# A change to a kernel

A Trainium2 kernel in Tile for eight cores. Each change is traced through the code before it is run; then its result is given, and at the end why.

## The inputs

From the reference program:

~~~python
D_MODEL = 2048
BATCH = 1
SEQ = 256
DEPTH = 2
HEAD_DIM = 128
N_HEADS = D_MODEL // HEAD_DIM
H_DIFF = N_HEADS // 4
H_FOX = (N_HEADS - H_DIFF) // 2
H_DIL = N_HEADS - H_FOX - H_DIFF
DIFF_QK_DIM = HEAD_DIM // 2
DIFF_V_DIM = HEAD_DIM
DIL_PATTERNS = ((128, 1), (512, 4), (2048, 16))
Q_BLOCK = 128
NUM_BUCKETS = 32
MAX_DISTANCE = 2048
D_FF = 4 * D_MODEL
N_MOD = 6
RMS_EPS = 1e-6
FOX_QKV = 3 * H_FOX * HEAD_DIM
DIL_QKV = 3 * H_DIL * HEAD_DIM
DIFF_QK = 4 * H_DIFF * DIFF_QK_DIM
DIFF_V = H_DIFF * DIFF_V_DIM
P_IN = FOX_QKV + H_FOX + DIL_QKV + DIFF_QK + DIFF_V
SPLIT_IDX = [FOX_QKV, FOX_QKV + H_FOX, FOX_QKV + H_FOX + DIL_QKV, FOX_QKV + H_FOX + DIL_QKV + DIFF_QK]
kernel_name = "hybrid_fox_dilated_diff_adaln"
_drawn_inputs = setup_float32
def setup_float32(seed: int = 0) -> dict:
    key = jax.random.key(0)
    ks = jax.random.split(key, 18)
    f32 = jnp.float32
    nrm = lambda k, shape, s: jax.random.normal(k, shape, f32) * s
    return {
        "x": nrm(ks[0], (BATCH, SEQ, D_MODEL), 1.0),
        "c": nrm(ks[1], (BATCH, D_MODEL), 1.0),
        "w_ada": nrm(ks[2], (DEPTH, D_MODEL, N_MOD * D_MODEL), 0.5 * D_MODEL ** -0.5),
        "b_ada": nrm(ks[3], (DEPTH, N_MOD * D_MODEL), 0.02),
        "norm1_g": 1.0 + nrm(ks[4], (DEPTH, D_MODEL), 0.05),
        "w_in": nrm(ks[5], (DEPTH, D_MODEL, P_IN), D_MODEL ** -0.5),
        "b_forget": 2.0 + nrm(ks[6], (DEPTH, H_FOX), 0.5),
        "lambda_q1": nrm(ks[7], (DEPTH, DIFF_QK_DIM), 0.1),
        "lambda_k1": nrm(ks[8], (DEPTH, DIFF_QK_DIM), 0.1),
        "lambda_q2": nrm(ks[9], (DEPTH, DIFF_QK_DIM), 0.1),
        "lambda_k2": nrm(ks[10], (DEPTH, DIFF_QK_DIM), 0.1),
        "diff_subln_g": 1.0 + nrm(ks[11], (DEPTH, DIFF_V_DIM), 0.05),
        "w_out": nrm(ks[12], (DEPTH, D_MODEL, D_MODEL), D_MODEL ** -0.5),
        "norm2_g": 1.0 + nrm(ks[13], (DEPTH, D_MODEL), 0.05),
        "w_mlp1": nrm(ks[14], (DEPTH, D_MODEL, D_FF), D_MODEL ** -0.5),
        "w_mlp2": nrm(ks[15], (DEPTH, D_FF, D_MODEL), D_FF ** -0.5),
        "rel_table": nrm(ks[16], (NUM_BUCKETS, H_DIL + H_DIFF), 0.5),
        "final_norm_g": 1.0 + nrm(ks[17], (D_MODEL,), 0.05),
    }
def setup_float32(seed=0):
    import zlib
    import numpy as np
    out = dict(_drawn_inputs(seed))
    spreads = {}
    factors = {'lambda_q1': 3.587,
     'lambda_k1': 5.643,
     'lambda_q2': 8.0,
     'lambda_k2': 7.144,
     'diff_subln_g': 4.45}
    for name, (base, spread) in spreads.items():
        noise = np.random.default_rng([zlib.crc32(name.encode()), seed]).standard_normal(out[name].shape)
        drawn = base * np.exp(spread * noise) if base else spread * noise
        out[name] = __import__('jax').numpy.asarray(drawn.astype(out[name].dtype))
    for name, factor in factors.items():
        out[name] = (out[name] * factor).astype(out[name].dtype)
    return out
def setup_inputs():
    return {k: jnp.asarray(v).astype(jnp.bfloat16) for k, v in setup_float32(0).items()}
~~~

## The kernel

This version passes the check below. Parts that the changes do not touch are left out, as marked.

~~~python
import math
import numpy as np
import ml_dtypes
import concourse.bass as bass
from concourse import mybir
BF = mybir.dt.bfloat16
F32 = mybir.dt.float32
ALU = mybir.AluOpType
ACT = mybir.ActivationFunctionType
AX = mybir.AxisListType
GROUPS = [list(range(8))]
D = 2048
EPS = 1e-6
NEG = -1.0e30
LAM_INIT = [0.8 - 0.6 * math.exp(-0.3 * l) for l in range(2)]
def input_shard_spec():
    m = ("core_a", "core_b", "hbm")
    return {
        "x": (None, None, m),
        "norm1_g": (None, m),
        "norm2_g": (None, m),
        "final_norm_g": (m,),
        "w_out": (None, None, m),
        "w_mlp1": (None, None, m),
        "w_mlp2": (None, m, None),
    }
def _bucket(dist):
    n = np.maximum(dist, 0)
    nf = np.maximum(n, 1).astype(np.float32)
    large = 16 + (np.log(nf / np.float32(16)) / np.float32(math.log(128.0)) * np.float32(16)).astype(np.int32)
    return np.where(n < 16, n, np.minimum(large, 31))
def _onehot():
    dist = np.arange(384) - 127
    e = np.zeros((35, 384), np.float32)
    ok = dist >= 0
    b = _bucket(dist)
    for j in range(384):
        if ok[j]:
            e[b[j], j] = 1.0
    c = ok * ((dist <= 128).astype(int) + (dist % 4 == 0) + (dist % 16 == 0))
    lc = np.where(c > 0, np.log(np.maximum(c, 1)), NEG)
    hi = lc.astype(ml_dtypes.bfloat16)
    lo = np.where(c > 0, lc - hi.astype(np.float64), 0.0)
    e[32] = hi.astype(np.float32)
    e[33] = lo
    e[34] = np.where(ok, 0.0, NEG)
    return np.ascontiguousarray(e[:, ::-1]).astype(ml_dtypes.bfloat16)
def _core_table():
    t = np.zeros((8, 128, 40), np.float32)
    for r in range(8):
        fox, dil, diff = r < 3, 3 <= r < 6, r >= 6
        if diff:
            t[r, :64, 0] = 64 ** -0.5
            t[r, 64:, 1] = 64 ** -0.5
            t[r, :, 2] = -0.5
            t[r, :, 3] = 1.0
        else:
            t[r, :, 0] = 128 ** -0.5
            t[r, :, 4] = 1.0
        for s in range(2):
            if fox:
                t[r, :, 5 + s * 6 + 2 * r + s] = 1.0
            else:
                t[r, :32, 17 + s * 10 + 2 * r - 6 + s] = 1.0
            if dil:
                t[r, 32:34, 17 + s * 10] = 1.0
            else:
                t[r, 34, 17 + s * 10] = 1.0
    return t
def kernel(tc, ins, outs):
    nc = tc.nc
    V, A, T, S = nc.vector, nc.scalar, nc.tensor, nc.sync
    ident_np = np.eye(128, dtype=np.float32)
    tri_np = np.triu(np.ones((128, 128), np.float32))
    pair = np.concatenate([ident_np, tri_np, ident_np[::-1]], axis=1).astype(ml_dtypes.bfloat16).view(np.float32)
    c_cst = nc.inline_tensor(
        np.concatenate([np.broadcast_to(pair, (8, 128, 192)), _core_table()], axis=2).copy(), name="c_cst"
    )
    c_hot = nc.inline_tensor(_onehot(), name="c_hot")
    loads = []
    depth = [4]
    def load(out, in_):
        d = S.dma_start(out, in_)
        if len(loads) >= depth[0]:
            tc.add_manual_dep(
                d.ins, loads[-depth[0]].ins.name,
                mybir.DependencyInfo(mybir.DependencyClass.Sync, mybir.DependencyReason.DATA),
                reason="bounded queue",
            )
        loads.append(d)
    with tc.sbuf_pool(name="sb", bufs=1) as P, tc.sbuf_pool(name="wk", bufs=2) as WK, tc.psum_pool(
        name="ps", bufs=1
    ) as PS:
        wout = {0: P.tile([128, 16, 256], BF, name="wout0", tag="wout")}
        for q in range(2):
            src = ins["w_out"][0].rearrange("(k p) n -> p k n", p=128)[:, 4 * q:4 * q + 4, :]
            load(wout[0][:, 4 * q:4 * q + 4, :], src)
        pid = S.partition_id()
        apid = A.partition_id()
        cst = P.tile([128, 232], F32, name="cst")
        hot = P.tile([35, 384], BF, name="hot")
        rows = P.tile([14, 256], BF, name="rows")
        rows2 = P.tile([5, 256], BF, name="rows2")
        crow = P.tile([16, 128], BF, name="crow")
        relx = P.tile([35, 10], BF, name="relx")
        bfg = P.tile([128, 12], BF, name="bfg")
        lamr = P.tile([1, 4, 128], BF, name="lamr")
        xin = P.tile([128, 2, 256], BF, name="xin")
        A.preload_act_table_set("natural_log_exp_and_others")
        V.memset(relx[:], 1.0)
        V.memset(rows2[:], 0.0)
        A.dma_start(crow[:], ins["c"][0, :].rearrange("(k p) -> k p", p=128))
        A.dma_start(relx[0:32, :], ins["rel_table"][:, :])
        A.dma_start(hot[:], c_hot[:, :])
        A.dma_start(cst[:], c_cst[bass.ds(apid, 1), :, :].rearrange("o p n -> (o p) n"))
        A.dma_start(rows[0:12, :], ins["b_ada"].rearrange("l (j n) -> (l j) n", n=D)[:, bass.ds(apid * 256, 256)])
        wf = P.tile([128, 2, 2, 6], BF, name="wf")
        for l in range(2):
            A.dma_start(
                wf[:, l], ins["w_in"][l, bass.ds(apid * 256, 256), 2304:2310].rearrange("(j p) n -> p j n", p=128)
            )
        G = nc.gpsimd
        G.dma_start(rows[12:14, :], ins["norm1_g"][:, :])
        G.dma_start(xin[:], ins["x"][0].rearrange("(h p) n -> p h n", p=128))
        G.dma_start(rows2[0:2, :], ins["norm2_g"][:, :])
        G.dma_start(rows2[2:3, :], ins["final_norm_g"].rearrange("(o n) -> o n", o=1))
        G.dma_start(rows2[3:5, 0:128], ins["diff_subln_g"][:, :])
        G.dma_start(bfg[:], ins["b_forget"].rearrange("l h -> (l h)").partition_broadcast(128))
        for i, n in enumerate(("lambda_q1", "lambda_k1", "lambda_q2", "lambda_k2")):
            G.dma_start(lamr[:, i, :], ins[n].rearrange("(o l) d -> o (l d)", o=1))
        cb = cst[:, 0:192].bitcast(BF)
        ident, tri, flip = cb[:, 0:128], cb[:, 128:256], cb[:, 256:384]
        tab = cst[:, 192:232]
        identf = P.tile([128, 128], F32, name="identf")
        trix = P.tile([128, 128], BF, name="trix")
        V.tensor_copy(identf[:], ident)
        V.tensor_scalar(trix[:], tri, 1.0, None, ALU.subtract)
        ones = P.tile([128, 128], F32, name="ones")
        onesb = P.tile([128, 128], BF, name="onesb")
        oned = P.tile([128, 128], BF, name="oned")
        epst = P.tile([128, 1], F32, name="epst")
        onet = P.tile([128, 1], F32, name="onet")
        V.memset(ones[:], 1.0)
        V.memset(onesb[:], 1.0)
        V.memset(oned[:], 1.0 / 128)
        V.memset(epst[:], EPS)
        V.memset(onet[:], 1.0)
        wada = {}
        def load_ada(l, j):
            w = P.tile([128, 16, 256], BF, name=f"wada{l}_{j}", tag="wada", bufs=4)
            src = ins["w_ada"][l].rearrange("(k p) n -> p k n", p=128)
            for q in range(4):
                load(w[:, 4 * q:4 * q + 4, :], src[:, 4 * q:4 * q + 4, bass.ds(pid * 256 + j * D, 256)])
            wada[l, j] = w
        r3 = S.snap((pid * 11) >> 5)
        r6 = S.snap((pid + 2) >> 3)
        why = "follows from the core index being in range(8)"
        def within(v, hi):
            return nc.s_assert_within(v, 0, hi, skip_runtime_bounds_check_because=why)
        r3 = within(r3, 2)
        r6 = within(r6, 1)
        qb = within(S.snap(pid * 256 + r3 * 1542 - r6 * 6), 4870)
        kb = within(S.snap(qb + 768 - r6 * 256), 5382)
        vb = within(S.snap(qb + 1536 - r6 * 512), 5894)
        win = {}
        def forget_columns(l):
            V.tensor_copy(
                win[l][:, :, 768:774].rearrange("p (r j) n -> p r j n", j=2),
                wfg[0][:, :, l * 12:(l + 1) * 12].rearrange("p r (j n) -> p r j n", j=2),
            )
        wfg = []
        def load_win(l, extra=()):
            w = P.tile([128, 16, 774], BF, name=f"win{l}", tag="win")
            src = ins["w_in"][l].rearrange("(k p) n -> p k n", p=128)
            n = 0
            for o, base in ((512, vb), (0, qb), (256, kb)):
                depth[0] = 3 if l == 1 and o != 512 else 4
                for q in range(4):
                    load(w[:, 4 * q:4 * q + 4, o:o + 256], src[:, 4 * q:4 * q + 4, bass.ds(base, 256)])
                    n += 1
                    if n in extra:
                        extra[n]()
            depth[0] = 4
            win[l] = w
        def load_wout(l):
            first = 2 if l == 0 else 0
            if l:
                wout[l] = P.tile([128, 16, 256], BF, name=f"wout{l}", tag="wout")
            src = ins["w_out"][l].rearrange("(k p) n -> p k n", p=128)
            for q in range(first, 4):
                load(wout[l][:, 4 * q:4 * q + 4, :], src[:, 4 * q:4 * q + 4, :])
        w1 = {}
        def load_w1(l):
            src = ins["w_mlp1"][l].rearrange("(k p) n -> p k n", p=128)
            for g in range(4):
                w = P.tile([128, 16, 256], BF, name=f"w1_{l}_{g}", tag=f"w1_{g}")
                depth[0] = 3 if g == 1 else 4
                for q in range(4):
                    load(w[:, 4 * q:4 * q + 4, :], src[:, 4 * q:4 * q + 4, g * 256:(g + 1) * 256])
                w1[l, g] = w
        w2 = {}
        def load_w2(l):
            src = ins["w_mlp2"][l].rearrange("(k p) n -> p k n", p=128)
            for g in range(4):
                w = P.tile([128, 8, 512], BF, name=f"w2_{l}_{g}", tag=f"w2_{g}")
                for q in range(4):
                    load(w[:, 2 * q:2 * q + 2, :], src[:, 2 * q:2 * q + 2, g * 512:(g + 1) * 512])
                w2[l, g] = w
        def mmt(name):
            return PS.tile([128, 512], F32, name=name, tag="mm", bufs=4)
        def att(name, dt=F32):
            return PS.tile([128, 512], dt, name=name, tag="sp", bufs=2)
        def tpt(name, dt=F32):
            return PS.tile([128, 512], dt, name=name, tag="small", bufs=2)
        def small(name, dt=F32):
            return PS.tile([128, 512], dt, name=name, tag="small", bufs=2)
        def exchange(dst, src, stream, **kw):
            with tc.collective(replica_groups=GROUPS, shared_outs=[dst[:]], sems=1, stream=stream) as cc:
                inc = cc.remote_dma_broadcast_einops(dst[:], src[:], remote_sem=cc.sems[0], **kw)
                cc.wait_inc(cc.sems[0], inc, acquire=[dst[:]])
        def gather(dst, src, stream):
            exchange(dst, src, stream, repeat="R p f -> S p R f")
        def alltoall(dst, src, stream):
            exchange(dst, src, stream, rearrange="R p S f -> S p R f")
        mods = {}
        mps, latest = {}, {}
        def mod(l, j, add=True):
            ps = small(f"mod{l}_{j}")
            w = wada[l, j]
            for cc in range(2):
                for k in range(16):
                    T.matmul(
                        ps[:, cc * 32:(cc + 1) * 32], w[:, k, cc * 128:(cc + 1) * 128],
                        cT[:, k:k + 1].to_broadcast([128, 32]), start=(k == 0), stop=(k == 15),
                    )
            mps[l, j] = ps
            if add:
                mod_add(l, j)
        def mod_dve(l, j):
            w = wada[l, j]
            accs = [WK.tile([128, 256], F32, name=f"macc{l}_{j}{i}", tag=f"macc{i}", bufs=1) for i in range(2)]
            for k in range(16):
                acc = accs[k % 2]
                if k < 2:
                    i = V.tensor_scalar(acc[:], w[:, k, :], cTf[:, k:k + 1], None, ALU.mult)
                else:
                    i = V.scalar_tensor_tensor(acc[:], w[:, k, :], cTf[:, k:k + 1], acc[:], ALU.mult, ALU.add)
                tc.add_manual_dep(
                    i.ins, latest["mm"].ins.name,
                    mybir.DependencyInfo(mybir.DependencyClass.Sync, mybir.DependencyReason.DATA),
                    reason="not ahead of the chain's work",
                )
                yield accs
        def mod_sum(l, j, accs):
            acc, parts = accs[0], WK.tile([128, 2, 256], BF, name=f"mparts{l}_{j}", tag="mparts", bufs=1)
            V.tensor_tensor(acc[:], acc[:], accs[1][:], ALU.add)
            V.tensor_copy(parts[:, 0, :], acc[:])
            V.tensor_tensor(parts[:, 1, :], acc[:], parts[:, 0, :], ALU.subtract)
            ps = small(f"mod{l}_{j}")
            for cc in range(2):
                for i in range(2):
                    T.matmul(
                        ps[:, cc * 32:(cc + 1) * 32], parts[:, i, cc * 128:(cc + 1) * 128], onesb[:, 0:32],
                        start=(i == 0), stop=(i == 1),
                    )
            mps[l, j] = ps
            mod_add(l, j)
        def steps(gen, n):
            for _ in range(n):
                x = next(gen)
            return x
        def mod_add(l, j):
            m = P.tile([128, 2], F32, name=f"mods{l}_{j}")
            V.tensor_tensor(
                m[:], mps[l, j][:, 0:64].rearrange("p (c n) -> p c n", c=2)[:, :, 0], vT[:, :, l * 6 + j], ALU.add
            )
            mods[l, j] = m
        def gain(l, j, row, name):
            g = P.tile([128, 2], F32, name=name)
            V.scalar_tensor_tensor(g[:], mods[l, j][:], 1.0, vT[:, :, row], ALU.add, ALU.mult)
            return g
        def c_vector():
            tp = att("tp_c", BF)
            T.transpose(tp[:, 0:16], crow[:], ident[0:16, 0:16])
            V.tensor_copy(cT[:], tp[:, 0:16])
            V.tensor_copy(cTf[:], tp[:, 0:16])
        def small_vectors():
            tp2 = att("tp_r", BF)
            for cc in range(2):
                T.transpose(tp2[:, cc * 32:cc * 32 + 14], rows[:, cc * 128:(cc + 1) * 128], ident[0:14, 0:14])
            V.tensor_copy(vT[:, :, 0:14], tp2[:, 0:64].rearrange("p (c n) -> p c n", c=2)[:, :, 0:14])
        def more_vectors():
            tp2 = att("tp_r2", BF)
            for cc in range(2):
                T.transpose(tp2[:, cc * 32:cc * 32 + 5], rows2[:, cc * 128:(cc + 1) * 128], ident[0:5, 0:5])
            V.tensor_copy(vT[:, :, 14:17], tp2[:, 0:64].rearrange("p (c n) -> p c n", c=2)[:, :, 0:3])
            V.tensor_copy(gsub[:], tp2[:, 3:5])
        cT = P.tile([128, 16], BF, name="cT")
        cTf = P.tile([128, 16], F32, name="cTf")
        gsub = P.tile([128, 2], F32, name="gsub")
        vT = P.tile([128, 2, 17], F32, name="vT")
        xres = []
        def load_x():
            for h in range(2):
                tx = att(f"tx{h}", BF)
                for j in range(2):
                    T.transpose(tx[:, j * 128:(j + 1) * 128], xin[:, h, j * 128:(j + 1) * 128], ident)
                xr = WK.tile([128, 2, 128], F32, name=f"xres{h}", tag=f"xres{h}")
                V.tensor_copy(xr[:], tx[:, 0:256].rearrange("p (j t) -> p j t", j=2))
                xres.append(xr)
        def rel_columns():
            relp = P.tile([35, 2, 10], F32, name="relp")
            V.tensor_tensor(
                relp[:], tab[0:35, 17:37].rearrange("p (s n) -> p s n", s=2),
                relx[:].unsqueeze(1).to_broadcast([35, 2, 10]), ALU.mult,
            )
            relf = P.tile([35, 2], F32, name="relf")
            V.tensor_reduce(relf[:], relp[:], AX.X, ALU.add)
            V.tensor_copy(relb[:], relf[:])
        relb = P.tile([35, 2], BF, name="relb")
        toep = nc.dram_tensor("toeplitz", [2, 2, 384], BF)
        bias = P.tile([128, 2, 2, 256], BF, name="bias")
        bhi, blo = bias[:, :, 0, :], bias[:, :, 1, :]
        btab = P.tile([2, 2, 384], BF, name="btab")
        def bias_table():
            bp = mmt("bp")
            T.matmul(bp[0:2, 0:384], relb[:], hot[:], start=True, stop=True)
            A.copy(btab[:, 0, :], bp[0:2, 0:384])
            return bp
        def bias_low(bp):
            V.tensor_tensor(btab[:, 1, :], bp[0:2, 0:384], btab[:, 0, :], ALU.subtract)
        wr = []
        def bias_out():
            wr.append(S.dma_start(toep[:, :, :], btab[:]))
        def bias_in():
            src = bass.AP(toep, 1, [[1, 128], [768, 2], [384, 2], [1, 256]])
            d = S.dma_start(bias[:], src)
            tc.add_manual_dep(
                d.ins, wr[0].ins.name,
                mybir.DependencyInfo(mybir.DependencyClass.Sync, mybir.DependencyReason.DATA),
                reason="table written",
            )
        nlam, lam1p, gbl = [], [], []
        def lambdas():
            lp = P.tile([1, 2, 128], F32, name="lp")
            V.tensor_tensor(lp[:, 0, :], lamr[:, 0, :], lamr[:, 1, :], ALU.mult)
            V.tensor_tensor(lp[:, 1, :], lamr[:, 2, :], lamr[:, 3, :], ALU.mult)
            ls = P.tile([1, 2, 2], F32, name="ls")
            V.tensor_reduce(ls[:], lp[:].rearrange("p a (l d) -> p a l d", l=2), AX.X, ALU.add)
            le = P.tile([1, 2, 2], F32, name="le")
            A.activation(le[:], ls[:], ACT.Exp)
            lam1 = P.tile([1, 2], F32, name="lam1")
            V.tensor_tensor(lam1[:], le[:, 0, :], le[:, 1, :], ALU.subtract)
            return lam1
        def lambdas2(lam1):
            lps = small("lps")
            T.matmul(lps[:, 0:2], ones[0:1, :], lam1[:], start=True, stop=True)
            for l in range(2):
                n = P.tile([128, 1], F32, name=f"nlam{l}")
                V.scalar_tensor_tensor(n[:], lps[:, l:l + 1], LAM_INIT[l], tab[:, 3:4], ALU.add, ALU.mult)
                V.tensor_scalar(n[:], n[:], -1.0, None, ALU.mult)
                nlam.append(n)
                n1 = P.tile([128, 1], F32, name=f"lam1p{l}")
                V.tensor_scalar(n1[:], n[:], 1.0, None, ALU.add)
                lam1p.append(n1)
                g = P.tile([128, 1], F32, name=f"gbl{l}")
                V.tensor_scalar(g[:], gsub[:, l:l + 1], 1.0 - LAM_INIT[l], tab[:, 3:4], ALU.mult, ALU.mult)
                V.tensor_tensor(g[:], g[:], tab[:, 4:5], ALU.add)
                gbl.append(g)
        def new_msg(nm, h):
            return WK.tile([128, 130], F32, name=f"msg{nm}", tag=f"msg{h}")
        def scale_x(xr, G, msgf):
            msg = msgf[:].bitcast(BF)
            for j in range(2):
                V.tensor_scalar(msg[:, j * 129:j * 129 + 128], xr[:, j, :], G[:, j:j + 1], None, ALU.mult)
            return msgf
        def square_x(xr, nm, h):
            sq = WK.tile([128, 2, 128], BF, name=f"sq{nm}", tag=f"sq{h}")
            A.activation(sq[:], xr[:], ACT.Square)
            return sq
        def sum_sq(sq, out, nm):
            sp = small(f"ssq{nm}")
            for j in range(2):
                T.matmul(sp[:, 0:1], sq[:, j, :], onesb[:, 0:1], start=(j == 0), stop=(j == 1))
            V.tensor_copy(out, sp[:, 0:1])
        def post_x(msgf, sh, nm, h, after=None):
            i = V.tensor_copy(msgf[:].bitcast(BF)[:, 0:258].rearrange("p (j n) -> p j n", j=2)[:, :, 128], sh[:])
            if after is not None:
                tc.add_manual_dep(
                    i.ins, after.ins.name,
                    mybir.DependencyInfo(mybir.DependencyClass.Sync, mybir.DependencyReason.DATA),
                    reason="weights first",
                )
            dst = P.tile([128, 8, 130], F32, name=f"xg{nm}", tag=f"xg{h}")
            gather(dst, msgf, h)
            return dst
        def prepare_x(l, h, which, G):
            nm = f"{l}{which}{h}"
            with tc.high_priority():
                sq = square_x(xres[h], nm, h)
                return scale_x(xres[h], G, new_msg(nm, h)), sq
        def send_x(l, h, which, ready, sh):
            msgf, sq = ready
            nm = f"{l}{which}{h}"
            with tc.high_priority():
                sum_sq(sq, msgf[:, 129:130], nm)
            return post_x(msgf, sh, nm, h)
        def rstd_of(parts, nm, h, n=128):
            with tc.high_priority():
                s8 = WK.tile([n, 1], F32, name=f"s8{nm}", tag=f"s8{h}")
                V.tensor_reduce(s8[:], parts, AX.XY, ALU.add)
                A.activation(s8[:], s8[:], ACT.Ln, bias=epst[0:n, :], scale=1.0 / D)
                r = WK.tile([n, 1], F32, name=f"rstd{nm}", tag=f"rstd{h}")
                A.activation(r[:], s8[:], ACT.Exp, scale=-0.5)
                return r
        def rstd_start(xg, nm, h):
            r = rstd_of(xg[:, :, 129:130], nm, h)
            rhl = WK.tile([128, 2], BF, name=f"rhl{nm}", tag=f"rhl{h}")
            with tc.high_priority():
                V.tensor_copy(rhl[:, 0:1], r[:])
                V.tensor_tensor(rhl[:, 1:2], r[:], rhl[:, 0:1], ALU.subtract)
            return r, rhl
        def rstd_rows(r, nm, h):
            rp = small(f"rp{nm}")
            for i in range(2):
                T.matmul(rp[:, 0:128], r[1][:, i:i + 1].to_broadcast([128, 128]), ident, start=(i == 0), stop=(i == 1))
            rb = WK.tile([128, 128], F32, name=f"rb{nm}", tag=f"rb{h}")
            V.tensor_copy(rb[:], rp[:, 0:128])
            return rb
        def chunk(xg, k, n=129):
            r, j = k // 2, k % 2
            return xg[:].bitcast(BF)[:, r, j * 129:j * 129 + n]
        qs = tab[:, 0:2]
        def proj(l, h, xg, st):
            w = win[l]
            nm = f"p{l}{h}"
            rr_ = rstd_start(xg, nm, h)
            r = rr_[0]
            pv = mmt(f"pv{nm}")
            for k in range(16):
                T.matmul(pv[:, 0:262], chunk(xg, k, 128), w[:, k, 512:774], start=(k == 0), stop=(k == 15))
                if k % 4 == 3:
                    yield 540
            if h == 0:
                pb = mmt(f"pb{nm}")
                for k in range(16):
                    T.matmul(
                        pb[:, 0:6], chunk(xg, k)[:, 128:129].to_broadcast([128, 128]), w[:, k, 768:774],
                        start=(k == 0), stop=(k == 15),
                    )
                yield 400
                for s in range(2):
                    for k in range(16):
                        T.matmul(
                            pb[:, 32 + s * 32:64 + s * 32], w[:, k, 512 + s * 128:512 + (s + 1) * 128],
                            chunk(xg, k)[:, 128:129].to_broadcast([128, 32]), start=(k == 0), stop=(k == 15),
                        )
                yield 800
            pq = mmt(f"pq{nm}")
            for k in range(16):
                for s in range(2):
                    latest["p"] = T.matmul(
                        pq[:, s * 129:(s + 1) * 129], w[:, k, s * 128:(s + 1) * 128], chunk(xg, k),
                        start=(k == 0 and s == 0), stop=(k == 15), skip_group_check=True,
                    )
                if k % 4 == 3:
                    yield 540
                if k != 7:
                    continue
                if h == 0:
                    vbias = WK.tile([128, 6], F32, name=f"vb{l}", tag="vbias", bufs=1)
                    V.tensor_tensor(vbias[:], pb[:, 0:6], bfg[:, l * 6:(l + 1) * 6], ALU.add)
                    vc = WK.tile([128, 2], F32, name=f"vc{l}", tag="vc")
                    V.tensor_scalar(
                        vc[:], pb[:, 32:96].rearrange("p (s n) -> p s n", s=2)[:, :, 0], lam1p[l][:], None, ALU.mult
                    )
                    dvb = WK.tile([128, 2, 128], BF, name=f"dvb{l}", tag="dvb", bufs=1)
                    for s in range(2):
                        V.tensor_scalar(dvb[:, s, :], ident, vc[:, s:s + 1], None, ALU.mult)
                    st["vbias"], st["dvb"] = vbias, dvb
                vbias = st["vbias"]
                z = WK.tile([128, 6], F32, name=f"z{nm}", tag="z")
                V.scalar_tensor_tensor(z[:], pv[:, 256:262], r[:], vbias[:], ALU.mult, ALU.add)
                za = WK.tile([128, 6], F32, name=f"za{nm}", tag="za")
                V.scalar_tensor_tensor(za[:], z[:], -1.0, z[:], ALU.mult, ALU.min)
                A.activation(za[:], za[:], ACT.Exp)
                A.activation(za[:], za[:], ACT.Ln, bias=onet[:])
                v = WK.tile([128, 256], BF, name=f"v{nm}", tag="v", bufs=3)
                V.tensor_scalar(v[:], pv[:, 0:256], r[:], None, ALU.mult)
                V.scalar_tensor_tensor(z[:], z[:], 0.0, za[:], ALU.min, ALU.subtract)
                lsel = WK.tile([128, 2, 6], F32, name=f"ls{nm}", tag="lsel")
                V.tensor_tensor(
                    lsel[:], tab[:, 5:17].rearrange("p (s n) -> p s n", s=2),
                    z[:].unsqueeze(1).to_broadcast([128, 2, 6]), ALU.mult,
                )
                lf = WK.tile([128, 2], F32, name=f"lf{nm}", tag="lf", bufs=3)
                V.tensor_reduce(lf[:], lsel[:], AX.X, ALU.add, negate=True)
                lfb = WK.tile([128, 2, 2], BF, name=f"lfb{nm}", tag="lfb", bufs=3)
                V.tensor_copy(lfb[:, 0, :], lf[:])
                V.tensor_tensor(lfb[:, 1, :], lf[:], lfb[:, 0, :], ALU.subtract)
            rb = rstd_rows(rr_, nm, h)
            rbb = rb[:].unsqueeze(1).to_broadcast([128, 2, 128])
            pq3 = pq[:, 0:258].rearrange("p (s n) -> p s n", s=2)
            tq = WK.tile([128, 2, 128], F32, name=f"tq{nm}", tag="tq", bufs=1)
            V.tensor_tensor(tq[:], pq3[:, :, 0:128], rbb, ALU.mult)
            bq = WK.tile([128, 2, 2], F32, name=f"bq{nm}", tag="bq")
            for m in range(2):
                V.tensor_scalar(bq[:, :, m], pq3[:, :, 128], qs[:, m:m + 1], None, ALU.mult)
            q = WK.tile([128, 2, 2, 128], BF, name=f"q{nm}", tag="q")
            for s in range(2):
                V.tensor_scalar(q[:, s, 0, :], tq[:, s, :], qs[:, 0:1], bq[:, s, 0:1], ALU.mult, ALU.add)
                A.activation(q[:, s, 1, :], tq[:, s, :], ACT.Identity, bias=bq[:, s, 1:2], scale=qs[:, 1:2])
            pk = mmt(f"pk{nm}")
            for k in range(16):
                for s in range(2):
                    T.matmul(
                        pk[:, s * 128:(s + 1) * 128], w[:, k, 256 + s * 128:256 + (s + 1) * 128], chunk(xg, k, 128),
                        start=(k == 0 and s == 0), stop=(k == 15), skip_group_check=True,
                    )
                if k % 4 == 3:
                    yield 540
            kT = WK.tile([128, 2, 128], BF, name=f"k{nm}", tag="kT", bufs=3)
            V.tensor_tensor(kT[:], pk[:, 0:256].rearrange("p (s n) -> p s n", s=2), rbb, ALU.mult)
            st[h] = (q, kT, v, lfb)
        def attention(l, h, st):
            nm = f"a{l}{h}"
            q = st[h][0]
            nk = h + 1
            w = nk * 128
            nmx = WK.tile([128, 2, 2], F32, name=f"nmx{nm}", tag="nmx")
            den = WK.tile([128, 2, 2], F32, name=f"den{nm}", tag="den")
            e = WK.tile([128, 2, 2, w], BF, name=f"e{nm}", tag=f"e{h}", bufs=1)
            dg = WK.tile([128, 2, 2, 128], BF, name=f"dgr{nm}", tag="dgr", bufs=1)
            aT = WK.tile([128, 2, nk, 128], BF, name=f"aT{nm}", tag=f"aT{h}", bufs=1)
# ... lines 535 to 602 left out
            sq = WK.tile([128, 256], BF, name=f"ysq{nm}", tag="ysq", bufs=1)
# ... lines 604 to 608 left out
            with tc.high_priority():
                rn = WK.tile([128, 256], F32, name=f"rn{nm}", tag="rn", bufs=1)
                A.activation(rn[:], np_[:, 0:256], ACT.Ln, bias=epst[:])
                A.activation(rn[:], rn[:], ACT.Exp, scale=tab[:, 2:3])
                y = WK.tile([128, 256], BF, name=f"y{nm}", tag=f"y{h}")
                V.scalar_tensor_tensor(y[:], yp[:, 0:256], gbl[l][:], rn[:], ALU.mult, ALU.mult)
            dst = P.tile([128, 8, 256], BF, name=f"yg{l}{h}", tag=f"yg{h}")
            gather(dst, y, h)
            st["y", h] = dst
        def update_x(ps, g, h, nm):
            with tc.high_priority():
                xn = WK.tile([128, 2, 128], F32, name=f"xres{nm}", tag=f"xres{h}")
                for j in range(2):
                    V.scalar_tensor_tensor(xn[:, j, :], ps[:, j * 128:(j + 1) * 128], g[:, j:j + 1], xres[h][:, j, :], ALU.mult, ALU.add)
            xres[h] = xn
        def out_proj(l, h, yg):
            w = wout[l]
            ps = mmt(f"po{l}{h}")
            for k in range(16):
                for j in range(2):
                    T.matmul(
                        ps[:, j * 128:(j + 1) * 128], w[:, k, j * 128:(j + 1) * 128],
                        yg[:, k // 2, (k % 2) * 128:(k % 2 + 1) * 128],
                        start=(k == 0 and j == 0), stop=(k == 15), skip_group_check=True,
                    )
            update_x(ps, mods[l, 2], h, f"o{l}{h}")
        def mlp1(l, h, g, xg, rd, h1):
            w = w1[l, g]
            nm = f"m{l}{h}{g}"
            if g == 0 and h == 0:
                rd["r"] = rstd_start(xg, f"m{l}{h}", h)
            ps = mmt(f"ps{nm}")
            for k in range(16):
                for t in range(2):
                    T.matmul(
                        ps[:, t * 129:(t + 1) * 129], w[:, k, t * 128:(t + 1) * 128], chunk(xg, k),
                        start=(k == 0 and t == 0), stop=(k == 15), skip_group_check=True,
                    )
                if k % 4 == 3:
# ... lines 648 to 652 left out
            t1 = WK.tile([128, 2, 128], F32, name=f"t1{nm}", tag="t1")
            V.tensor_tensor(t1[:], p3[:, :, 0:128], rb[:].unsqueeze(1).to_broadcast([128, 2, 128]), ALU.mult)
            b1 = WK.tile([128, 2], F32, name=f"b1{nm}", tag="b1")
            V.tensor_copy(b1[:], p3[:, :, 128])
            t2 = WK.tile([128, 2, 128], BF, name=f"t2{nm}", tag="t2")
# ... lines 658 to 660 left out
        def mlp2(l, h, g, h1, part):
            w = w2[l, g]
            for u in range(2):
                ps = mmt(f"p2{l}{h}{g}{u}") if u == 0 or g == 3 else ps
                c = 0 if g == 3 else u * 256
                for t in range(2):
                    for k in range(8):
                        latest["mm"] = T.matmul(
                            ps[:, c + t * 128:c + (t + 1) * 128], w[:, k, (2 * u + t) * 128:(2 * u + t + 1) * 128],
                            h1[:, k, :], start=(k == 0), stop=(k == 7),
# ... lines 671 to 686 left out
        def send_part(l, h, part):
            dst = P.tile([128, 8, 256], BF, name=f"rr{l}{h}", tag=f"yg{h}")
            alltoall(dst, part, h)
            return dst
        def reduce_x(l, h, dst):
            ps = mmt(f"pr{l}{h}")
            for r in range(8):
                T.matmul(ps[:, 0:256], ident, dst[:, r, :], start=(r == 0), stop=(r == 7))
            update_x(ps, mods[l, 5], h, f"r{l}{h}")
        def keep_warm(n):
            ps = mmt("warm")
            for _ in range(n):
                T.matmul(ps[:].rearrange("p (a b) -> p a b", b=16), ident, cT[:].unsqueeze(1).to_broadcast([128, 32, 16]), start=True, stop=True)
        def run(gen):
            for _ in gen:
                pass
        def weave(chain, filler):
            for need in chain:
                got = 0
                while got < need:
                    c = next(filler, None)
                    if c is None:
                        break
                    got += c
        gf = vT[:, :, 16]
        last = {}
        def row_bcast(col, name, dt=F32):
            rp = small(f"{name}p")
            for j in range(2):
                d = WK.tile([128, 128], F32, name=f"{name}d{j}", tag="dg")
                V.tensor_scalar(d[:], identf[:], col[:, j:j + 1], None, ALU.mult)
                T.matmul(rp[:, j * 128:(j + 1) * 128], ones[:], d[:], start=True, stop=True)
            t = P.tile([128, 256], dt, name=name)
            A.copy(t[:], rp[:, 0:256])
            return t
        def last_split(h):
            x = WK.tile([128, 2, 2, 128], BF, name=f"xs{h}", tag=f"sq{h}x", bufs=1)
            V.tensor_copy(x[:, 0], xres[h][:])
            V.tensor_tensor(x[:, 1], xres[h][:], x[:, 0], ALU.subtract)
            last.setdefault("x", []).append(x)
        def last_diag():
            dg2 = P.tile([128, 2, 128], BF, name="dg2")
            for j in range(2):
                V.tensor_scalar(dg2[:, j, :], identf[:], mods[1, 5][:, j:j + 1], None, ALU.mult)
            last["dg2"] = dg2
        def last_start(h, t0, nt):
            ps = []
            for j in range(2):
                ps.append((att if h == 0 or t0 == 0 else small)(f"pl{h}{t0}{j}") if j == 0 or t0 else ps[0])
                for i in range(2):
                    T.matmul(
                        ps[j][0:nt, j * 128:(j + 1) * 128], last["x"][h][:, i, j, t0:t0 + nt], ident,
                        start=((j == 0 or t0 > 0) and i == 0), stop=False, skip_group_check=True,
                    )
            return ps
        def last_send(h, t0, nt, ps, rr, send):
            nm = f"f{h}{t0}"
            msgf = WK.tile([nt, 130], F32, name=f"m{nm}", tag=f"msg{h}")
            ss = WK.tile([nt, 2], F32, name=f"ss{nm}", tag="ssl")
            V.memset(msgf[:, 129:130], 0.0)
            sq = WK.tile([nt, 256], BF, name=f"sq{nm}", tag=f"sq{h}")
# ... lines 748 to 768 left out
        def final_stores(parts):
            sums, outs_ = {}, {}
            def reduce_(i):
                _, nt, dst, _ = parts[i]
                s8 = WK.tile([nt, 1], F32, name=f"fs8{i}", tag=f"fs8{i}", bufs=1)
                V.tensor_reduce(s8[:], dst[:, :, 128:129], AX.XY, ALU.add)
                A.activation(s8[:], s8[:], ACT.Ln, bias=epst[0:nt, :], scale=1.0 / D)
                A.activation(s8[:], s8[:], ACT.Exp, scale=-0.5)
                sums[i] = s8
            def out_tile(i):
                nt = parts[i][1]
                if i < 2:
                    outs_[i] = P.tile([nt, 8, 256], BF, name=f"of{i}", tag=f"yg{i}")
                else:
                    outs_[i] = late(f"of{i}")[0:nt, 0:8, :]
            def store(i, k):
                t0, nt, dst, ways = parts[i]
                c = ways[k]
                src, o = dst.bitcast(BF), outs_[i]
                V.tensor_scalar(o[:, c, :], src[:, c, 0:256], sums[i][:], None, ALU.mult)
                S.dma_start(outs[0][0, t0:t0 + nt, :].rearrange("p (r n) -> p r n", r=8)[:, c, :], o[:, c, :])
# ... lines 790 to 804 left out
        def late(name):
            return P.tile([128, 16, 256], BF, name=name, tag="wada", bufs=4)
# ... lines 807 to 814 left out
                            T.matmul(
                                ps[:, c:c + nt], w[:, k, t * 128:(t + 1) * 128], h1[:, k, t0:t0 + nt],
                                start=(k == 0), stop=(k == 7),
                            )
                    src = ps[:, 0:4 * nt].rearrange("p (r n) -> p r n", r=2)
                    with tc.high_priority():
                        if g % 2 == 0:
                            A.copy(part[:, 2 * g:2 * g + 2, :], src)
                        else:
                            V.tensor_copy(part[:, 2 * g:2 * g + 2, :], src)
                    yield 1056
            yield part
        order = tc.manual_schedule(
            engines={mybir.EngineType.PE, mybir.EngineType.DVE, mybir.EngineType.Activation, mybir.EngineType.SP}
        )
        order.__enter__()
        load_ada(0, 1)
        load_ada(0, 0)
        rel_columns()
        c_vector()
        load_x()
        sqs = [square_x(xres[h], f"0a{h}", h) for h in range(2)]
        msgs = [new_msg(f"0a{h}", h) for h in range(2)]
        mod(0, 1, False)
        bps = bias_table()
        small_vectors()
        mod_add(0, 1)
        G1 = gain(0, 1, 12, "G1_0")
        for h in range(2):
            sum_sq(sqs[h], msgs[h][:, 129:130], f"0a{h}")
        for h in range(2):
            scale_x(xres[h], G1, msgs[h])
        bias_low(bps)
        wfg.append(P.tile([128, 8, 24], BF, name="wfg"))
        gather(wfg[0], wf[:].rearrange("p l j n -> p (l j n)"), 2)
        load_win(0, {4: bias_out, 7: bias_in})
        forget_columns(0)
        load_wout(0)
        load_ada(0, 2)
        load_ada(0, 4)
        depth[0] = 3
        load_ada(0, 3)
        depth[0] = 4
        load_w1(0)
        load_w2(0)
        load_ada(0, 5)
        load_ada(1, 1)
        load_ada(1, 0)
        load_win(1)
        depth[0] = 3
        load_wout(1)
        depth[0] = 4
        load_ada(1, 2)
        load_ada(1, 4)
        depth[0] = 3
        load_ada(1, 3)
        load_w1(1)
        load_w2(1)
        load_ada(1, 5)
        mod(0, 0)
        xg = [post_x(msgs[0], mods[0, 0], "0a0", 0)]
        keep_warm(8)
        lam1 = lambdas()
        order.__exit__(None, None, None)
        order = tc.manual_schedule(engines={mybir.EngineType.PE, mybir.EngineType.SP})
        order.__enter__()
        first = proj(0, 0, xg[0], st := {})
        for _ in range(7):
            next(first)
        more_vectors()
        lambdas2(lam1)
        next(first)
        xg.append(post_x(msgs[1], mods[0, 0], "0a1", 1, latest["p"]))
        for l in range(2):
            run(first)
            second = proj(l, 1, xg[1], st)
            weave(attention(l, 0, st), second)
            run(second)
            G2 = [None]
            xg = [None, None]
            def between():
                mod(l, 2)
                yield 800
                mod(l, 4)
                G2[0] = gain(l, 4, 14 + l, f"G2_{l}")
                out_proj(l, 0, st["y", 0])
                ready = prepare_x(l, 0, "b", G2[0])
                yield 2900
                mod(l, 3)
                yield 800
                xg[0] = send_x(l, 0, "b", ready, mods[l, 3])
                yield 100
                keep_warm(3)
                yield 900
                if l == 1:
                    last["gf"] = row_bcast(gf, "gfrow")
                else:
                    keep_warm(2)
                yield 500
                keep_warm(3)
            fill = between()
            weave(attention(l, 1, st), fill)
            run(fill)
            h1 = [WK.tile([128, 8, 128], BF, name=f"h1{l}{h}", tag=f"h1{h}", bufs=1) for h in range(2)]
            rd = [{}, {}]
            run(mlp1(l, 0, 0, xg[0], rd[0], h1[0]))
            run(mlp1(l, 0, 1, xg[0], rd[0], h1[0]))
            out_proj(l, 1, st["y", 1])
            ready = prepare_x(l, 1, "b", G2[0])
            g2 = mlp1(l, 0, 2, xg[0], rd[0], h1[0])
            next(g2), next(g2)
            xg[1] = send_x(l, 1, "b", ready, mods[l, 3])
            run(g2)
            rd[1]["r"] = rstd_start(xg[1], f"m{l}1", 1)
            run(mlp1(l, 0, 3, xg[0], rd[0], h1[0]))
            ga, gb = (mlp1(l, 1, g, xg[1], rd[1], h1[1]) for g in range(2))
            for _ in range(4):
                next(ga)
            next(gb), next(gb)
            run(ga)
            run(gb)
            for g in range(2, 4):
                run(mlp1(l, 1, g, xg[1], rd[1], h1[1]))
            if l == 1:
                last_split(0)
                last_split(1)
                order.__exit__(None, None, None)
                order = tc.manual_schedule(engines={mybir.EngineType.PE, mybir.EngineType.SP, mybir.EngineType.Pool})
                order.__enter__()
            part = [WK.tile([128, 8, 256], BF, name=f"part{l}{h}", tag=f"part{h}", bufs=1) for h in range(2)]
            if l == 1:
                def view(name, n, dt=BF):
                    flat = late(name)[:].rearrange("p a b -> p (a b)").bitcast(dt)
                    return flat[:, 0:8 * n].rearrange("p (r n) -> p r n", r=8)
                dsts = [
                    P.tile([128, 8, 256], BF, name="rr10", tag="yg0")[:], view("rt0", 128), view("rt64", 128),
                    P.tile([128, 8, 130], F32, name="gf00", tag="xg0")[:],
                    P.tile([128, 8, 130], F32, name="gf10", tag="xg1")[0:64], view("gf164", 130, F32)[0:64],
                ]
                with tc.collective(replica_groups=GROUPS, shared_outs=dsts, sems=6, stream=0) as cc:
                    def send(i, **kw):
                        def f(src):
                            inc = cc.remote_dma_broadcast_einops(dsts[i], src[:], remote_sem=cc.sems[i], **kw)
                            cc.wait_inc(cc.sems[i], inc, acquire=[dsts[i]])
                            return dsts[i]
                        return f
# ... lines 961 to 969 left out
                    for i, t0 in enumerate((0, 64)):
# ... lines 971 to 974 left out
                        for n, x in enumerate(mlp2_part(1, 1, t0, 64, h1[1], pt)):
                            if (i, n) == (1, 2):
                                mod_sum(1, 5, acc)
                                last_diag()
                        rts.append(send(1 + i, **a2a)(x))
                    ps = last_start(0, 0, 128)
                    fg = [last_send(0, 0, 128, ps, rr, send(3, **ag))]
                    ps = last_start(1, 0, 64)
                    fg.append(last_send(1, 0, 64, ps, rts[0], send(4, **ag)))
                    ps = last_start(1, 64, 64)
                    fg.append(last_send(1, 64, 64, ps, rts[1], send(5, **ag)))
                order.__exit__(None, None, None)
                order = tc.manual_schedule(
# ... lines 988 to 1012 left out
            next(part2)
            xg = [send_x(1, 0, "a", ready, mods[1, 0]), None]
            run(part2)
            run(mlp2(l, 1, 3, h1[1], part[1]))
# ... lines 1017 to 1022 left out
            next(first), next(first)
            xg[1] = send_x(1, 1, "a", ready, mods[1, 0])
        order.__exit__(None, None, None)
~~~

## The check

Each version is built for the chip and then run in the instruction-level simulator with its race detector on. The run must end, and the outputs must be finite and agree with the reference within bounds. A version can fail by a data race, a semaphore race, a deadlock, NaN or inf, wrong values, a read of memory that it has not written, or a refusal by the build. The simulator fills memory that was never written with NaN and refuses most reads of bytes that still belong to an earlier tile. Tile gives a tile its slot at its first write; tiles of one tag take their slots in the order in which the code first writes them, while other ready work may be reordered; a deadlock over slots is found when the kernel is built.

## Change 1, to the kernel above

~~~diff
--- before.py
+++ after.py
@@ -77,7 +77,7 @@
         np.concatenate([np.broadcast_to(pair, (8, 128, 192)), _core_table()], axis=2).copy(), name="c_cst"
     )
     c_hot = nc.inline_tensor(_onehot(), name="c_hot")
-    loads = []
+    loads, latest = [], {}
     depth = [4]
     def load(out, in_):
         d = S.dma_start(out, in_)
@@ -178,6 +178,8 @@
                 for q in range(4):
                     load(w[:, 4 * q:4 * q + 4, o:o + 256], src[:, 4 * q:4 * q + 4, bass.ds(base, 256)])
                     n += 1
+                    if n == 10:
+                        latest["k"] = loads[-1]
                     if n in extra:
                         extra[n]()
             depth[0] = 4
@@ -223,7 +225,7 @@
         def alltoall(dst, src, stream):
             exchange(dst, src, stream, rearrange="R p S f -> S p R f")
         mods = {}
-        mps, latest = {}, {}
+        mps = {}
         def mod(l, j, add=True):
             ps = small(f"mod{l}_{j}")
             w = wada[l, j]
@@ -459,7 +461,7 @@
             pq = mmt(f"pq{nm}")
             for k in range(16):
                 for s in range(2):
-                    latest["p"] = T.matmul(
+                    T.matmul(
                         pq[:, s * 129:(s + 1) * 129], w[:, k, s * 128:(s + 1) * 128], chunk(xg, k),
                         start=(k == 0 and s == 0), stop=(k == 15), skip_group_check=True,
                     )
@@ -884,7 +886,7 @@
         more_vectors()
         lambdas2(lam1)
         next(first)
-        xg.append(post_x(msgs[1], mods[0, 0], "0a1", 1, latest["p"]))
+        xg.append(post_x(msgs[1], mods[0, 0], "0a1", 1, latest["k"]))
         for l in range(2):
             run(first)
             second = proj(l, 1, xg[1], st)
~~~

### Trace

1. The diff, hunk by hunk.
   - Hunk 1: `loads, latest = [], {}` creates the dictionary earlier, beside `loads`. No memory is touched.
   - Hunk 2: inside `load_win`, `if n == 10: latest["k"] = loads[-1]` stores a handle to one DMA that writes tag `win`.
   - Hunk 3: the old creation of `latest` goes; `mps` stays.
   - Hunk 4: the matmul in `proj` no longer stores `latest["p"]`.
   - Hunk 5: `post_x(msgs[1], ..., latest["k"])` makes the DVE copy into `msg1`'s shift columns wait for that DMA instead of for a `pq` matmul.

2. Hunks 1 and 3. Does any user of `latest` see a different dictionary? `load_win`, `mod_dve`, `proj` and `mlp2` are closures in `kernel`, and the second assignment is deleted, so a single object serves all of them. `latest["mm"]` is still stored by `mlp2` at its matmul and read by `mod_dve`. This closes.

3. Hunk 4. The printed readers of `latest["p"]` come to one, the `post_x` call, and hunk 5 replaces it. A reader in left-out lines cannot be checked. The matmul itself keeps its operands and flags.

4. Hunk 2, which DMA is number 10? The loop runs over `(512, vb), (0, qb), (256, kb)`, four loads each. For n = 1 to 4 the columns are 512:768, for 5 to 8 they are 0:256, for 9 to 12 they are 256:512. So n = 10 is the q = 1 load of the key columns, `w[:, 4:8, 256:512]`. `n += 1` and the store follow `load(...)`, so `loads[-1]` is that DMA. The extras `{4: bias_out, 7: bias_in}` do not append to `loads`.

5. For which layer is the handle held when hunk 5 reads it? The test on `n` has no test on `l`. `load_win(0, {4: bias_out, 7: bias_in})` stores layer 0's key load. Later in the same prologue, after `load_ada(1, 0)`, the line `load_win(1)` runs all twelve trips and overwrites the entry with layer 1's tenth load. Only afterwards come `mod(0, 0)`, the first `post_x`, `first = proj(0, 0, ...)`, and the call with `latest["k"]`. The handle is therefore the load into `win1`, not `win0`.

6. When can that DMA run? `win1` is `P.tile([128, 16, 774], BF, name=f"win{l}", tag="win")` in pool `sb` with `bufs=1`. There is one slot, held by `win0` from its first write. `win1` gets the slot only after `win0` is released, and the release depends on every accessor of `win0`.

7. Who are `win0`'s accessors? `forget_columns(0)` writes it. `proj(0, 0, xg[0], st)` reads it through `w = win[l]`. In the loop's first trip, `second = proj(l, 1, xg[1], st)` with l = 0 reads it again: `T.matmul(pv[:, 0:262], chunk(xg, k, 128), w[:, k, 512:774], ...)`, then the `pq` and `pk` matmuls, k = 0, a middle k = 8 and the last k = 15, all with `xg[1]` as an operand.

8. Does `xg[1]` depend on the copy that now waits? In `post_x` the copy writes columns 128 and 257 of `msgf`'s bf16 view, then `gather(dst, msgf, h)` reads all of `msgf` and fills `dst`, which is `xg[1]`. The gather must follow the copy by read-after-write, and `cc.wait_inc(..., acquire=[dst[:]])` holds the readers of `dst`.

9. The chain closes on itself. The copy waits for load 10 of `win1` (a Sync edge). That load waits for the `win` slot. The slot waits for `proj(0, 1)`'s matmuls on `win0`. Those wait for the gather into `xg[1]`, which waits for the copy. Could another `win` slot or an earlier release break it? `bufs=1` allows no second slot, and no accessor of `win0` can be dropped from its release.

10. Was the former edge free of this? `latest["p"]` was the last `pq` matmul traced from `proj(0, 0, ...)`, which needs `xg[0]` and `win0` only. Neither needs `xg[1]`, so the new wait is what adds the cycle.

11. Other places: the new edge targets an instruction traced earlier, and adds no tile, PSUM bank or operand. `msgs[1]`'s other columns are written by `scale_x` and `sum_sq` as before. No race or unwritten read arises from these lines.

12. Weighing: the cycle exists on every schedule and on all cores, because the overwrite occurs during tracing. Nothing else found competes with it. The forecast is a deadlock over the `win` slot, which the build should find, or else a hang.

Verdict before the run: it deadlocks (chance of passing: 3 in 100).

### Result

The version deadlocked.

~~~text
concourse.bass_interp.DeadlockException: Deadlock detected!
Tile win1_349 (needed by I-1528, InstTensorCopy from kernel.py::167) is waiting for a slot of tag 'win' of pool 'sb' (bufs=1); all of that tag's slots are held by win0_261.
Tile wada1_1_339 (needed by I-340, InstDMACopy from kernel.py::83) is waiting for a slot of tag 'wada' of pool 'sb' (bufs=4); all of that tag's slots are held by wada0_2_279, wada0_3_289, wada0_4_284, wada0_5_334.
If the tiles on a line above must be live at the same time, raise bufs= for their tag or give some of them another tag.
Core 0, ins I-341, InstDMACopy from kernel.py::83 deadlocked waiting for instruction I-340, InstDMACopy from kernel.py::83 to start in instruction I-341
Core 0, ins I-342, InstDMACopy from kernel.py::83 deadlocked waiting for instruction I-341, InstDMACopy from kernel.py::83 to start in instruction I-342
Core 0, ins I-347, InstDMACopy from kernel.py::83 deadlocked waiting for instruction I-340, InstDMACopy from kernels/tile_own_1220f38a0da
~~~

## Trying a fix

Steps 5 and 9 found it: `win1_349` waits on `win0_261` in the one `win` slot. I-340, the load of `wada1_1_339`, also stalls ahead of `win1`'s loads; its four holders include `wada0_2_279`. The repair must keep layer 0's handle. The message is cut.

~~~diff
--- before.py
+++ after.py
@@ -179,5 +179,5 @@
                     load(w[:, 4 * q:4 * q + 4, o:o + 256], src[:, 4 * q:4 * q + 4, bass.ds(base, 256)])
                     n += 1
-                    if n == 10:
+                    if l == 0 and n == 10:
                         latest["k"] = loads[-1]
                     if n in extra:
~~~

With the test on `l`, `load_win(1)` stores nothing, so the copy into `msg1` waits for layer 0's tenth load. That load needs the first use of the `win` slot and earlier loads only, none of which needs `xg[1]`. The slot and buffer totals stay the same. The remaining risk is the earlier gather on stream 1, no longer held behind a `pq` matmul, which could expose an ordering fault in another place. Data dependencies still cover the printed accesses. Chance of passing: 90 in 100.

The patched version passed the check.

The run confirms that the copy can wait for layer 0's tenth load; nothing was run on a chip. The patch cures the fault and gives up no part of the change. No other printed place needs it. The forecast's "earlier loads only" is false: `{4: bias_out, 7: bias_in}` puts two more DMAs ahead on SP, and `bias_out` needs `btab`. The ordering fault it feared on stream 1 did not show.

## Why change 1 failed

The rule comes from the code and the message: an instruction may not wait on work that needs a slot, or a queue position, freed only after that instruction. The queue side closes through PE: `mod(0, 2)`, which reads one of the held `wada` tiles, stands after `proj(0, 1)` in the manual order. Before the change, the copy waited on a `pq` matmul of `proj(0, 0)`, which needs neither `win1` nor `xg[1]`.

On a chip. The build stops while the instructions are being ordered, so no program exists and nothing reaches a chip.

The trace in hindsight. The forecast of a deadlock was right. Step 5 decided it, and steps 6 to 9 hold.

The trace left out the second loop in the message: the manual SP order stops at a load for a `wada` slot, ahead of every load into `win1`.

Step 3 left open an unseen reader of `latest["p"]`. The patched version also drops that store and passes, which settles the doubt. Step 12's choice between a build stop and a hang is settled by the message.

To carry over. When a manual dependency takes a handle from a dictionary that a helper fills, list every call of that helper traced before the read, and check which tile's load the last one stored, whose release that load needs, and what stands ahead of it in its engine's order.
